# A change to a kernel

A Trainium2 kernel in raw Bass. Each change is traced through the code before it is run; then its result is given, and at the end why.

## The inputs

From the reference program:

~~~python
D_MODEL = 1024
BATCH = 1
SEQ = 1024
DEPTH = 2
N_MIXERS = 2
N_SB = (DEPTH + 1) // 2
N_MLA = DEPTH // 2
HEAD_DIM = 64
N_SB_HEADS = 12
N_MLA_HEADS = 12
MLA_Q_RANK = 768
MLA_KV_RANK = 256
MLA_NOPE = 64
MLA_ROPE = 32
MLA_QK = MLA_NOPE + MLA_ROPE
MLA_V = 64
N_MEM = 256
N_MEM_HEADS = 4
MEM_HEAD_DIM = 64
MEM_Q = N_MEM_HEADS * MEM_HEAD_DIM
MIX_WIDTH = N_SB_HEADS * HEAD_DIM + MEM_Q
SB_IN = 3 * N_SB_HEADS * HEAD_DIM + MEM_Q
MLA_IN = MLA_Q_RANK + MLA_KV_RANK + MLA_ROPE + MEM_Q
D_FF = -(-8 * D_MODEL // (3 * 256)) * 256
Q_BLOCK = 128
ROPE_THETA = 10000.0
EPS = 1e-6
kernel_name = "hybrid_stickbreak_mla_memory_swiglu"
_drawn_inputs = setup_inputs
def setup_inputs(seed: int = 0) -> dict:
    key = jax.random.key(seed)
    ks = iter(jax.random.split(key, 32))
    def w(shape, fan_in, extra=1.0):
        return jax.random.normal(next(ks), shape, jnp.float32) * (fan_in ** -0.5) * extra
    def gain(shape):
        return 1.0 + 0.05 * jax.random.normal(next(ks), shape, jnp.float32)
    res_scale = (2.0 * DEPTH) ** -0.5
    x = jax.random.normal(next(ks), (BATCH, SEQ, D_MODEL), jnp.float32)
    mem = jax.random.normal(next(ks), (BATCH, N_MEM, D_MODEL), jnp.float32)
    offset = jax.random.randint(next(ks), (BATCH, 1), 0, 1024, dtype=jnp.int32)
    positions = offset + jnp.arange(SEQ, dtype=jnp.int32)[None, :]
    return {
        "x": x,
        "mem": mem,
        "positions": positions,
        "ln_attn": gain((DEPTH, D_MODEL)),
        "w_out": w((DEPTH, MIX_WIDTH, D_MODEL), MIX_WIDTH, res_scale),
        "ln_mem": gain((DEPTH, D_MODEL)),
        "w_mem_kv": w((DEPTH, D_MODEL, 2 * MEM_Q), D_MODEL),
        "g_qn_mem": gain((DEPTH, MEM_HEAD_DIM)),
        "g_kn_mem": gain((DEPTH, MEM_HEAD_DIM)),
        "ln_ffn": gain((DEPTH, D_MODEL)),
        "w_ffn_gu": w((DEPTH, D_MODEL, 2 * D_FF), D_MODEL),
        "w_ffn_down": w((DEPTH, D_FF, D_MODEL), D_FF, res_scale),
        "sb_w_in": w((N_SB, D_MODEL, SB_IN), D_MODEL),
        "mla_w_in": w((N_MLA, D_MODEL, MLA_IN), D_MODEL),
        "mla_q_norm": gain((N_MLA, MLA_Q_RANK)),
        "mla_w_q_up": w((N_MLA, MLA_Q_RANK, N_MLA_HEADS * MLA_QK), MLA_Q_RANK),
        "mla_kv_norm": gain((N_MLA, MLA_KV_RANK)),
        "mla_w_kv_up": w((N_MLA, MLA_KV_RANK, N_MLA_HEADS * (MLA_NOPE + MLA_V)), MLA_KV_RANK),
        "mla_g_qn": gain((N_MLA, MLA_QK)),
        "mla_g_kn": gain((N_MLA, MLA_QK)),
    }
def setup_inputs(seed=0):
    import zlib
    import numpy as np
    out = dict(_drawn_inputs(seed))
    spreads = {}
    factors = {'ln_attn': 3.249,
     'ln_mem': 8.0,
     'g_qn_mem': 8.0,
     'g_kn_mem': 8.0,
     'mla_q_norm': 8.0,
     'mla_kv_norm': 8.0,
     'mla_g_qn': 8.0,
     'mla_g_kn': 8.0}
    for name, (base, spread) in spreads.items():
        noise = np.random.default_rng([zlib.crc32(name.encode()), seed]).standard_normal(out[name].shape)
        drawn = base * np.exp(spread * noise) if base else spread * noise
        out[name] = __import__('jax').numpy.asarray(drawn.astype(out[name].dtype))
    for name, factor in factors.items():
        out[name] = (out[name] * factor).astype(out[name].dtype)
    return out
~~~

## The kernel

This version passes the check below. Parts that the changes do not touch are left out, as marked.

~~~python
from contextlib import ExitStack
import concourse.bass as bass
import numpy as np
from concourse import mybir
P = 128
F32 = mybir.dt.float32
F32R = mybir.dt.float32r
I32 = mybir.dt.int32
ALU = mybir.AluOpType
ACT = mybir.ActivationFunctionType
AX = mybir.AxisListType.X
D = 1024
S = 1024
ND, NS = D // P, S // P
HALF = 512
# ... lines 16 to 19 left out
NOPE, ROPE = 64, 32
QK = NOPE + ROPE
Q_RANK, KV_RANK = 768, 256
# ... lines 23 to 27 left out
EPS = 1e-6
THETA = 10000.0
MASKED = -1e30
BASE = 16512
HT_AT = BASE
# ... lines 33 to 38 stand in the diff
    def __call__(self, name, shape, dtype=F32):
        size = int(np.prod(shape[1:])) * 4
        t = self.nc.alloc_sbuf_tensor_at(name, shape, dtype, offset=self.at)
        self.at += (size + 31) // 32 * 32
        assert self.at <= self.end, (name, self.at, self.end)
        return t
class Phase(ExitStack):
# ... lines 46 to 48 left out
    def semaphore(self, name):
        self.semaphores.append(self.nc.alloc_semaphore(name))
        return self.semaphores[-1]
# ... lines 52 to 56 left out
def as_f32(ap):
    return ap.bitcast(F32)
# ... lines 59 to 84 left out
def project_and_swiglu(nc, tag, k, x, x_dram, x_att, a_dram, ot_dram, w_out, gain, w_gu, w_down, psum, store_to, early):
    KB = 1024
    def place(name, at, shape, dtype=F32, base=WORK_AT, end=X_AT):
        return Memory(nc, base + int(at * KB), end)(f"{tag}_{name}", shape, dtype)
# ... lines 89 to 104 left out
    raw = [place(f"raw{s}", 20 + 8 * s, [P, ND, 2 * P]) for s in range(2)]
# ... lines 106 to 158 left out
    with Phase(nc) as ctx:
        sem = lambda n: ctx.semaphore(f"{tag}_{n}")
# ... lines 161 to 167 left out
        b_hi, b_lo = ([sem(f"b_{h}{n}") for n in range(7)] for h in ("hi", "lo"))
# ... lines 169 to 208 left out
        def _(sp):
            def load_gu(i, b):
                sp.dma_start(raw[b][:], gu_rows[:, :, bass.ds(i * 2 * P + b * FF, 2 * P)]).then_inc(gu_in[b], 16)
# ... lines 212 to 262 left out
            for name in ("s1", "s2", "s3", "s4"):
                sp.sem_inc(left_out[name], 16)
            def load_rows(q):
# ... lines 266 to 268 left out
                sp.dma_start(o_raw[q % 6][:], ot_dram[c * P:(c + 1) * P, r * HALF:(r + 1) * HALF]).then_inc(o_in[q % 6], 16)
# ... lines 270 to 404 left out
        def _(act):
# ... lines 406 to 529 left out
            for n, done, src in ((2, t2_made, t2), (4, t3_made, b12), (6, t4_made, b21)):
                for c in range(0, NH, 2):
                    act.wait_ge(done, c + 2)
# ... lines 533 to 570 left out
        def _(dve):
# ... lines 572 to 588 left out
                dve.tensor_tensor(moving[n]["lo"][:, c:c + chunks, :], src, as_f32(moving[n]["hi"][:, c:c + chunks, :]),
                                  ALU.subtract).then_inc(b_lo[n], chunks)
# ... lines 591 to 595 left out
            def lower_op(i, b, n):
                u = 2 * i + b
                dve.wait_ge(op_hi_done, PRODUCTS * u + n + 1)
                dve.tensor_tensor(op_lo[n][:], stationary(n, b), as_f32(op_hi[n][:]), ALU.subtract).then_inc(op_lo_done, 1)
# ... lines 600 to 688 left out
            for c in range(1, ND):
                dve.wait_ge(w_hi_done, w_split(c))
                dve.tensor_tensor(w_lo[c][:], w_raw[c % 2][:], as_f32(w_hi[c][:]), ALU.subtract).then_inc(w_lo_done, 1)
# ... lines 692 to 893 left out
class Attend:
    def __init__(self, nc, ctx, tag, mem, psum, k, jobs, keys_of, blocks_of, causal, scores, values, store,
                 rows_mem, ring, score_banks, out_banks=(6, 7), plan=None, extras={}, lag=1, wrap=False, low_mem=None,
                 query_scale=None):
        self.nc, self.k, self.jobs, self.causal, self.ring = nc, k, jobs, causal, ring
# ... lines 899 to 911 left out
        (self.scores_made, self.raw_max, self.nmax_done, self.exp_done, self.inv_done, self.rows_done,
         self.turned, self.hi_done, self.split_done, self.pv_made, self.tmp_done, self.out_done) = (
            ctx.semaphore(f"{tag}_{n}") for n in (
                "scores_made", "raw_max", "nmax_done", "exp_done", "inv_done", "rows_done", "turned",
                "hi_done", "split_done", "pv_made", "tmp_done", "out_done"))
        self.stored = [ctx.semaphore(f"{tag}_stored{s}") for s in range(2)]
# ... lines 918 to 950 left out
        self.opening, steps = steps, []
# ... lines 952 to 1014 left out
    def act(self, act, steps, turn=0, extra=None):
        for kind, *step in steps:
            if kind == "P":
                n, i = step
                s, keys = 4 * n + i, self.keys_of(4 * self.jobs[n % self.nj][1] + i)
                act.wait_ge(self.nmax_done, turn * self.ns + s + 1)
                if n >= self.ring:
                    act.wait_ge(self.turned, turn * self.nt + self.first[n - self.ring + 1])
# ... lines 1023 to 1044 left out
    def dve(self, dve, steps, turn=0, extra=None, ready=None):
        for kind, *step in steps:
            if kind == "S":
                n, i = step
                s, keys = 4 * n + i, self.keys_of(4 * self.jobs[n % self.nj][1] + i)
# ... lines 1050 to 1074 left out
            elif kind == "T":
# ... lines 1076 to 1078 left out
                dve.tensor_tensor(self.pt_lo[tau % self.np][:, c0:HALF], self.t_ps[tau % 2][:, c0:HALF],
                                  as_f32(self.pt_hi[tau % self.np][:, c0:HALF]), ALU.subtract).then_inc(self.split_done, 1)
# ... lines 1081 to 1093 left out
    def sync(self, sp, turn=0):
# ... lines 1095 to 1097 left out
    def finish(self, sp, turns=1):
# ... lines 1099 to 1108 left out
        def place(name, at, shape, dtype=F32, base=WORK_AT):
            return Memory(nc, base + int(at * KB), 229344)(f"{tag}_{name}", shape, dtype)
# ... lines 1111 to 1113 left out
        self.raw = [place(f"raw{n}", at, [P, 2, 2 * MEM_Q], F32, base) for n, (base, at) in enumerate(raws)]
        self.wkv_hi = [place(f"wkv_hi{n}", at, [P, 2, 2 * MEM_Q], F32R) for n, at in enumerate((52, 56, 60, 72))]
        self.wkv_lo = [place(f"wkv_lo{n}", at, [P, 2, 2 * MEM_Q], F32R) for n, at in enumerate((76, 80, 84, 88))]
        self.wq_raw = place("wq_raw", 44, [P, ND, MEM_Q])
# ... lines 1118 to 1123 left out
class EarlyMemory:
# ... lines 1125 to 1133 left out
    def load_weights(self, nc, sp, n):
        if n >= 3:
            sp.wait_ge(self.w_lo_done, n - 2)
        sp.dma_start(self.m.raw[n][:], self.rows[:, 2 * n:2 * n + 2, :]).then_inc(self.w_in[n], 16)
# ... lines 1138 to 1163 left out
    def upper_weights(self, act, n):
        act.wait_ge(self.w_in[n], 16)
        act.activation(self.m.wkv_hi[n][:], self.m.raw[n][:], ACT.Copy).then_inc(self.w_hi_done, 1)
    def lower_weights(self, pool, n):
        pool.wait_ge(self.w_hi_done, n + 1)
        pool.tensor_tensor(self.m.wkv_lo[n][:], self.m.raw[n][:], as_f32(self.m.wkv_hi[n][:]), ALU.subtract).then_inc(self.w_lo_done, 1)
# ... lines 1170 to 1187 left out
def memory_heads(nc, tag, k, m, early, x, x_dram, ln, mem_dram, ln_mem, w_kv, g_q, g_k, w_q, ht, psum, ot_dram, ahead, work):
    KB = 1024
    def place(name, at, shape, dtype=F32):
        return Memory(nc, WORK_AT + int(at * KB), X_AT)(f"{tag}_{name}", shape, dtype)
    NM = MEM // P
# ... lines 1193 to 1201 left out
    q_sq = [place(f"q_sq{s}", 16 + 2 * s, [P, HALF]) for s in range(2)]
# ... lines 1203 to 1212 left out
    with Phase(nc) as ctx:
        sem = lambda n: ctx.semaphore(f"{tag}_{n}")
        x_in = [sem(f"x_in{t}") for t in range(NS)] if x_dram is not None else None
        m_in, w_in, wq_in = [sem(f"m_in{t}") for t in range(NM)], [sem(f"w_in{n}") for n in range(4)], sem("wq_in")
# ... lines 1217 to 1239 left out
        def _(sp):
            if not early:
# ... lines 1242 to 1245 left out
                for n in range(4):
                    sp.dma_start(m.raw[n][:], kv_rows[:, 2 * n:2 * n + 2, :]).then_inc(w_in[n], 16)
# ... lines 1248 to 1252 left out
            sp.dma_start(m.wq_raw[:], q_rows).then_inc(wq_in, 16)
            sp.dma_start(gk[:], g_k.partition_broadcast(P)).then_inc(g_in, 16)
            with nc.allow_non_contiguous_dma("gains"):
                for a in range(2):
                    sp.dma_start(gq[a * HD:(a + 1) * HD, 0:1], g_q.unsqueeze(1)).then_inc(g_in, 16)
        @block.gpsimd
        def _(pool):
            if not early:
                constants.on_pool(pool)
                for n in range(4):
                    pool.wait_ge(w_hi_done, n + 1)
                    pool.tensor_tensor(m.wkv_lo[n][:], m.raw[n][:], as_f32(m.wkv_hi[n][:]), ALU.subtract).then_inc(w_lo_done, 1)
            pool.wait_ge(wq_hi_done, 1)
            pool.tensor_tensor(m.wq_lo[:], m.wq_raw[:], as_f32(m.wq_hi[:]), ALU.subtract).then_inc(wq_lo_done, 1)
        @block.scalar
        def _(act):
# ... lines 1269 to 1286 left out
            def queries(u):
# ... lines 1288 to 1291 left out
                act.activation(q_sq[u % 2][:], q_bank(u)[:], ACT.Square).then_inc(q_squared, 1)
# ... lines 1293 to 1304 left out
            if not early:
# ... lines 1306 to 1314 left out
                for n in range(4):
                    act.wait_ge(w_in[n], 16)
                    act.activation(m.wkv_hi[n][:], m.raw[n][:], ACT.Copy).then_inc(w_hi_done, 1)
# ... lines 1318 to 1322 left out
            act.wait_ge(wq_in, 16)
            if not early:
                act.wait_ge(w_lo_done, 4)
            act.activation(m.wq_hi[:], m.wq_raw[:], ACT.Copy).then_inc(wq_hi_done, 1)
# ... lines 1327 to 1343 left out
        def _(dve):
# ... lines 1345 to 1352 left out
            def lower_normed(g):
                for c in range(ND):
                    n = ND * g + c
                    dve.wait_ge(hi_done, n + 1)
                    dve.scalar_tensor_tensor(ht["lo"][:, c, group(g)], psum[(ND + n) % RING][:], m.gcol[:, c:c + 1],
                                             as_f32(ht["hi"][:, c, group(g)]), ALU.mult, ALU.subtract).then_inc(lo_done, 1)
            def queries(u):
                half, b = units[u]
                for a in range(2):
                    rows, others = slice(a * HD, (a + 1) * HD), slice((1 - a) * HD, (2 - a) * HD)
                    dve.wait_ge(q_hi, 2 * u + a + 1)
                    dve.scalar_tensor_tensor(q_st[others, 2 * b + a, group(half)], q_bank(u)[rows, :], gq[rows, 0:1],
                                             as_f32(q_st[rows, 2 * b + a, group(half)]), ALU.mult, ALU.subtract).then_inc(q_lo, 1)
# ... lines 1366 to 1387 left out
            for c in range(ND):
                dve.wait_ge(m_hi, c + 1)
                dve.scalar_tensor_tensor(mt["lo"][:, c, :], psum[c % RING][:, 0:MEM], m.mcol[:, c:c + 1],
                                         as_f32(mt["hi"][:, c, :]), ALU.mult, ALU.subtract).then_inc(m_lo, 1)
# ... lines 1392 to 1411 left out
            for a in range(2):
                dve.tensor_tensor(k_hl[:, 1, :, a, :], kk, as_f32(k_hl[:, 0, :, a, :]), ALU.subtract).then_inc(k_lo, 1)
# ... lines 1414 to 1502 left out
    mem = Memory(nc, WORK_AT + 40 * KB, WORK_AT + 71 * KB)
    with Phase(nc) as ctx:
# ... lines 1505 to 1510 left out
        sem = lambda n: ctx.semaphore(f"{tag}a_{n}")
# ... lines 1512 to 1607 left out
        def _(dve):
# ... lines 1609 to 1620 left out
            def lower(n):
                for j in range(2):
                    tau = 2 * n + j
                    dve.wait_ge(hi_done, tau + 1)
                    dve.tensor_tensor(pt_lo[tau % NP][:], t_ps[j][:], as_f32(pt_hi[tau % NP][:]), ALU.subtract).then_inc(split_done, 1)
# ... lines 1626 to 1644 left out
class Ahead:
    def __init__(self, raw, hi, lo, sources, at):
        self.raw, self.hi, self.lo, self.sources, self.at = raw, hi, lo, sources, at
        self.count = len(sources)
    def enter(self, ctx, tag):
        self.loaded = [ctx.semaphore(f"{tag}_loaded{n}") for n in range(self.count)]
        self.hi_done, self.lo_done = ctx.semaphore(f"{tag}_hi_done"), ctx.semaphore(f"{tag}_lo_done")
    def load(self, sp):
        for n in range(self.count):
            sp.dma_start(self.raw[n], self.sources[n]).then_inc(self.loaded[n], 16)
    def upper(self, act, n):
        act.wait_ge(self.loaded[n], 16)
        act.activation(self.hi[n], self.raw[n], ACT.Copy).then_inc(self.hi_done, 1)
# ... lines 1658 to 1660 left out
    def lower(self, pool, n):
        pool.wait_ge(self.hi_done, n + 1)
        pool.tensor_tensor(self.lo[n], self.raw[n], as_f32(self.hi[n]), ALU.subtract).then_inc(self.lo_done, 1)
class StickTiles:
    def __init__(self, nc, tag):
        def place(name, at, shape, dtype=F32):
            return Memory(nc, WORK_AT + int(at * 1024), 229344)(f"{tag}_{name}", shape, dtype)
# ... lines 1668 to 1670 left out
        self.raw = [place(f"raw{i}", 92 + 4 * i, [P, ND, P]) for i in range(3)]
# ... lines 1672 to 1713 left out
class FirstPair:
    UNITS = [("q", 1), ("k", 1), ("v", 1), ("q", 0), ("k", 0), ("v", 0)]
    def __init__(self, tiles, ahead, ht, bank):
        self.t, self.ahead, self.ht, self.bank = tiles, ahead, ht, bank
        self.pe_at = {3 + i: (i // 2, i % 2) for i in range(12)}
        self.dve_at = {4: [0], 6: [1], 7: ["h0"], 8: [2], 9: ["h1"], 10: [3], 11: ["h2"], 12: [4], 13: ["h3"], 14: [5]}
    def enter(self, ctx, tag):
        self.filled, self.emptied, self.split_hi, self.lowered = (
            ctx.semaphore(f"{tag}_{n}") for n in ("filled", "emptied", "split_hi", "lowered"))
    def pe(self, pe, at):
        if at in self.pe_at:
# ... lines 1725 to 1753 left out
class LatentKeys:
    def __init__(self, nc, tag, ahead, wk, ht, bank):
        KB = 1024
        self.ahead, self.wk, self.ht, self.bank, self.tag = ahead, wk, ht, bank, tag
# ... lines 1758 to 1761 left out
    def enter(self, ctx, tag):
        self.made, self.copied = ctx.semaphore(f"{tag}_k_made"), ctx.semaphore(f"{tag}_k_copied")
# ... lines 1764 to 1774 left out
        if at in self.pe_at:
            self.unit(pe, self.pe_at[at])
    def dve(self, dve, at):
        for t in self.dve_at.get(at, ()):
            dve.wait_ge(self.made, t + 1)
            dve.tensor_copy(self.k32[:, t, :], self.bank[:, 0:KV_RANK])
            dve.tensor_copy(self.k_rope[:, t, :], self.bank[:, KV_RANK:KV_RANK + ROPE]).then_inc(self.copied, 1)
def stick_breaking(nc, tag, k, w_in_dram, ht, psum, ot_dram, tiles):
    mem = Memory(nc, WORK_AT + 28 * 1024, WORK_AT + 71 * 1024)
    high = Memory(nc, WORK_AT + 75 * 1024, WORK_AT + 92 * 1024)
    q_st, k_hh, k_ll, v, stage = tiles.q_st, tiles.k_hh, tiles.k_ll, tiles.v, tiles.stage
    raw, w_hi, w_lo = tiles.raw, tiles.w_hi, tiles.w_lo
# ... lines 1787 to 1847 left out
    with Phase(nc) as ctx:
        sem = lambda n: ctx.semaphore(f"{tag}_{n}")
# ... lines 1850 to 1871 left out
        def _(sp):
            def load(i, g):
                sp.dma_start(raw[i][:], rows[:, :, g * P + i * SB_Q:g * P + i * SB_Q + P]).then_inc(w_in[i], 16)
            def store(g):
                for n, c in enumerate((1, 0)):
                    sp.wait_ge(out_done, 2 * g + n + 1)
                    sp.dma_start(ot_dram[g * P:(g + 1) * P, c * HALF:(c + 1) * HALF], o_out[n][:]).then_inc(stored[n], 16)
            for done, count in ((filled, F0 - 1), (emptied, F0 - 1), (split_hi, 1), (lowered, 3), (split_done, 1), (keys_hi, 2)):
                sp.sem_inc(done, count)
            for i in range(3):
                sp.sem_inc(w_in[i], 16)
                sp.sem_inc(w_hi_done[i], 1)
                sp.sem_inc(w_lo_done[i], 1)
# ... lines 1885 to 1895 left out
        def _(pool):
# ... lines 1897 to 1902 left out
            def step(t, g, last):
                x = NB * g + t
                if x < ALL:
# ... lines 1906 to 1908 left out
                    pool.tensor_tensor(run_lo[x % NR][:, f:HALF], run[x % NR][:, f:HALF],
                                       as_f32(run_hi[x % NR][:, f:HALF]), ALU.subtract).then_inc(run_split, 1)
# ... lines 1911 to 1920 left out
        def _(act):
            def upper(i, g):
                act.wait_ge(w_in[i], 16 * (g + 1))
                act.activation(w_hi[i][:], raw[i][:], ACT.Copy).then_inc(w_hi_done[i], 1)
# ... lines 1925 to 2161 left out
ROUND = 1.5 * 2.0**23
PI_IN = 3.1415925
def latent_weights(nc, tag):
    mem = Memory(nc, WORK_AT, WORK_AT + 27 * 1024)
# ... lines 2166 to 2172 stand in the diff
    pos_i, pos = over(f"{tag}_pos_i", [P, NS], I32), over(f"{tag}_pos", [P, NS])
    freq, gq, gk = over(f"{tag}_freq", [P, H]), over(f"{tag}_gq", [P, QK]), over(f"{tag}_gk", [P, ROPE])
    rows_tab = over(f"{tag}_rows_tab", [P, NS, P])
    ang, full, a, b, c, cos, sin = (over(f"{tag}_{n}", [P, NS, H]) for n in ("ang", "full", "a", "b", "c", "cos", "sin"))
    sq, kg = over(f"{tag}_sq", [P, NS, ROPE]), over(f"{tag}_kg", [P, NS, ROPE])
    q_sq, q_sum = ([over(f"{tag}_{n}{s}", [P, HALF]) for s in range(2)] for n in ("q_sq", "q_sum"))
    junk = over(f"{tag}_junk", [P, KV_RANK])
    ss, std, rstd = (over(f"{tag}_{n}", [P, NS]) for n in ("ss", "std", "rstd"))
    gcol, ones = over(f"{tag}_gcol", [P, NQ + NK]), over(f"{tag}_ones", [P, 2])
    k32, k_rope = keys.k32, keys.k_rope
    wq_raw, wq_hi, wq_lo = ring
    rows = w_dram.rearrange("(c p) n -> p c n", p=P)
    turns = [(g, c) for g in range(2) for c in range(NK)]
    units = [(b, half) for b in range(NQ) for half in range(2)]
    columns = lambda half: slice(half * HALF, (half + 1) * HALF)
    with Phase(nc) as ctx:
        sem = lambda n: ctx.semaphore(f"{tag}_{n}")
        wq_in = [sem(f"wq_in{s}") for s in range(2)]
        (g_in, rope_in, wq_hi_done, wq_lo_done, q_made, q_squared, q_hi, q_lo, q_summed, ss_made, k_squared, root, inverse, k_normed,
         turned, hi_done, lo_done, rope_done, sines, table_rows, table_made, table_out, made_ones) = (
# ... lines 2193 to 2198 stand in the diff
        def _(sp):
            def load(b):
                sp.dma_start(wq_raw[b % 2][:], rows[:, :, b * P:(b + 1) * P]).then_inc(wq_in[b % 2], 16)
            load(2)
            load(3)
            with nc.allow_non_contiguous_dma("gains and positions"):
                sp.dma_start(pos_i[:], positions.rearrange("b (t p) -> p (b t)", p=P)).then_inc(rope_in, 16)
                sp.dma_start(gcol[:, 0:NQ], gain_columns(q_gain)).then_inc(g_in, 16)
                sp.dma_start(gcol[:, NQ:], gain_columns(kv_gain)).then_inc(g_in, 16)
            sp.dma_start(gq[:], g_q.partition_broadcast(P)).then_inc(rope_in, 16)
            sp.dma_start(gk[:], g_k[NOPE:QK].partition_broadcast(P)).then_inc(rope_in, 16)
# ... lines 2210 to 2215 stand in the diff
                pool.wait_ge(wq_hi_done, b - 1)
                pool.tensor_tensor(wq_lo[b % 2][:], wq_raw[b % 2][:], as_f32(wq_hi[b % 2][:]), ALU.subtract).then_inc(wq_lo_done, 1)
            def add_squares(u):
                pool.wait_ge(q_squared, u + 1)
                if u >= 4:
                    pool.wait_ge(q_summed, u - 3)
                pool.tensor_tensor(q_sum[u % 2][:], q_sum[u % 2][:], q_sq[u % 2][:], ALU.add).then_inc(q_summed, 1)
            lower_weights(2)
            for u in range(2, 12):
# ... lines 2225 to 2230 stand in the diff
                count[0] += 1
                ins.then_inc(rope_done, 1)
                dve.wait_ge(rope_done, count[0])
            def lower_query(u):
                b, half = units[u]
                dve.wait_ge(q_hi, u + 1)
                dve.scalar_tensor_tensor(cq["lo"][:, b, columns(half)], psum[u % 4][:], gcol[:, b:b + 1],
                                         as_f32(cq["hi"][:, b, columns(half)]), ALU.mult, ALU.subtract).then_inc(q_lo, 1)
            def lower(n):
                g, c = turns[n]
                dve.wait_ge(hi_done, n + 1)
                dve.scalar_tensor_tensor(ckv["lo"][:, c, columns(g)], psum[6 + n % 2][:], gcol[:, NQ + c:NQ + c + 1],
                                         as_f32(ckv["hi"][:, c, columns(g)]), ALU.mult, ALU.subtract).then_inc(lo_done, 1)
# ... lines 2244 to 2293 left out
        def _(act):
            def upper_weights(b):
                act.wait_ge(wq_in[b % 2], 16 * ((b - 2) // 2 + 1))
                act.wait_ge(q_made, 2 * (b - 1))
                act.activation(wq_hi[b % 2][:], wq_raw[b % 2][:], ACT.Copy).then_inc(wq_hi_done, 1)
            def query(u):
# ... lines 2300 to 2303 left out
                act.activation((q_sum if b == 0 else q_sq)[u % 2][:], psum[u % 4][:], ACT.Square).then_inc(q_squared, 1)
                act.activation(cq["hi"][:, b, columns(half)], psum[u % 4][:], ACT.Copy, scale=gcol[:, b:b + 1]).then_inc(q_hi, 1)
                if half and b + 2 < NQ:
                    upper_weights(b + 2)
            def upper(n):
                g, c = turns[n]
                act.wait_ge(turned, n + 1)
                act.activation(ckv["hi"][:, c, columns(g)], psum[6 + n % 2][:], ACT.Copy,
                               scale=gcol[:, NQ + c:NQ + c + 1]).then_inc(hi_done, 1)
# ... lines 2313 to 2317 left out
            act.activation(std[:], ss[:], ACT.Sqrt, bias=k["eps"][:, 0:1], scale=1.0 / KV_RANK).then_inc(root, 1)
# ... lines 2319 to 2325 left out
                query(u)
                upper(u - 2)
            query(6)
            act.wait_ge(table_made, 1)
            for half in range(2):
# ... lines 2331 to 2336 stand in the diff
                b, half = units[u]
                if half == 0 and b >= 2:
                    pe.wait_ge(wq_lo_done, b - 1)
                if u >= 4:
                    pe.wait_ge(q_lo, u - 3)
                for c in range(ND):
                    last = product3(pe, psum[u % 4][:], wq_hi[b % 2][:, c, :], wq_lo[b % 2][:, c, :],
                                    ht["hi"][:, c, columns(half)], ht["lo"][:, c, columns(half)], c == 0, c == ND - 1)
# ... lines 2345 to 2367 left out
                query(u)
            pe.wait_ge(made_ones, 1)
            pe.wait_ge(table_out, 2)
            pe.wait_ge(q_summed, 10)
            for t in range(NS):
# ... lines 2373 to 2395 stand in the diff
    halves = [(h, half) for h in range(2) for half in range(2)]
    columns = lambda half: slice(half * HALF, (half + 1) * HALF)
    group = lambda n: slice(G // 2 * n, G // 2 * (n + 1))
    tiles = lambda n: slice(HT * n, HT * (n + 1))
    PARTS = ((0, 2), (2, 4), (4, 6))
    OPENING = ["kv 0", "kv 1", "kv 2", "kv 3", "q 0 0", "ksum 0", "q 0 1", "q 0 2", "knorm 0", "q 1 0", "q 1 1",
               "wk", "ksum 1", "q 1 2", "kturn 0", "ss 0", "knorm 1", "rq 0", "qnorm 0", "S", "S", "q 2 0", "q 2 1",
               "S", "kturn 1", "wq 0", "q 2 2", "q 3 0", "S", "S", "q 3 1", "S", "q 3 2", "S", "kturn 2", "ss 1",
               "wq 1", "rq 1", "kturn 3", "S", "v0", "qnorm 1"]
    extras = {0: ["q 0 0", "q 0 1"], 1: ["v1", "q 0 2"], 3: ["kv 0"], 4: ["kv 1"], 5: ["kv 2", "ksum 0"],
              6: ["kv 3", "knorm 0", "wk"], 7: ["q 1 0", "ksum 1", "q 1 1", "q 1 2", "knorm 1"], 8: ["ss 0", "rq 0"],
# ... lines 2407 to 2409 left out
    POOL_ORDER = ("v1", "ksq 0", "ksq 1", "krot 0", "qlo 0", "qlo 1", "krot 1", "qlo 2", "wq 0", "wq 1", "wk", "v0",
# ... lines 2411 to 2415 left out
    with Phase(nc) as ctx:
        def scores(pe, h, tile, out):
            rows, keys = slice(tile * P, (tile + 1) * P), (tile + 1) * P
# ... lines 2419 to 2428 left out
        sem = lambda n: ctx.semaphore(f"{tag}_{n}")
        (g_in, wk_in, wk_hi, wk_lo, kv_made, kv_out, k_squared, k_sums, k_logs, k_guess, k_chain, k_scale, k_normed, k_rope_done, k_turned, k_hi,
         k_split, q_made, q_scaled, q_squared, q_hi, q_split, ss_made, ss_out, ss_turned, q_chain, q_read, q_logs, q_guess, q_scale,
         v_hi, v_split, made_ones) = (
            sem(n) for n in ("g_in", "wk_in", "wk_hi", "wk_lo", "kv_made", "kv_out", "k_squared", "k_sums", "k_logs", "k_guess", "k_chain",
# ... lines 2434 to 2436 left out
        wq_in, wq_hi, wq_lo = ([sem(f"{n}{h}") for h in range(2)] for n in ("wq_in", "wq_hi", "wq_lo"))
# ... lines 2438 to 2440 left out
        opening = []
        for s in OPENING:
            if s == "S":
                row = next(n for n, r in enumerate(at_.opening) if n and r[0] == "S" or n == len(at_.opening) - 1)
                row = row if at_.opening[row][0] == "S" else row + 1
                opening += at_.opening[:row]
                at_.opening = at_.opening[row:]
            else:
                opening.append(("X", s))
        opening += at_.opening
# ... lines 2451 to 2454 left out
        def _(sp):
            def load_keys(g):
                sp.dma_start(wk_raw[:], k_rows[:, :, bass.ds(g * 2 * P, 2 * P)]).then_inc(wk_in, 16)
            def load_queries(h, g):
                sp.dma_start(wq_raw[h][:], q_rows[:, :, bass.ds(g * 2 * QK + h * QK, QK)]).then_inc(wq_in[h], 16)
            def load(g):
                for h in range(2):
                    sp.wait_ge(wq_lo[h], g)
                    load_queries(h, g)
# ... lines 2464 to 2472 stand in the diff
            load(1)
            with sp.Fori(0, PAIRS - 2) as g:
                load(g + 2)
                at_.sync(sp, g)
            for h in range(2):
                sp.wait_ge(wq_lo[h], PAIRS)
                load_queries(h, PAIRS - 1)
            sp.wait_ge(wk_lo, PAIRS)
            load_keys(PAIRS - 1)
# ... lines 2482 to 2485 left out
        def _(pool):
            def lower_values(h, n):
                pool.wait_ge(v_hi, n + 1)
                pool.tensor_tensor(v[:, h, :, HD:], v_head(h), as_f32(v[:, h, :, 0:HD]), ALU.subtract).then_inc(v_split, 1)
            def lower_keys(g):
                pool.wait_ge(wk_hi, g + 1)
                pool.tensor_tensor(wk["lo"][:], wk_raw[:], as_f32(wk["hi"][:]), ALU.subtract).then_inc(wk_lo, 1)
            def lower_queries(h, g):
                hi, lo, raw = wq["hi"][h], wq["lo"][h], wq_raw[h]
# ... lines 2495 to 2504 left out
            def rotate_keys(n, g):
                pool.wait_ge(k_scale, 2 * g + n + 1)
                for a in range(2):
                    pool.tensor_tensor(k4[:, tiles(n), :, NOPE + a * ROPE:NOPE + (a + 1) * ROPE],
                                       k_rot[:, tiles(n), :].unsqueeze(2).broadcast_to([P, HT, 2, ROPE]),
                                       rk[:, group(n)].rearrange("p (t h) -> p t h", h=2).unsqueeze(3).broadcast_to([P, HT, 2, ROPE]),
                                       ALU.mult).then_inc(k_rope_done, 1)
            def lower_scaled(n, g):
                h, half = halves[n]
                pool.wait_ge(q_hi, 4 * g + n + 1)
                pool.tensor_tensor(qt["lo"][:, h, columns(half)], q32[:, h, columns(half)], as_f32(qt["hi"][:, h, columns(half)]), ALU.subtract).then_inc(q_split, 1)
            def step(what, g):
# ... lines 2517 to 2524 left out
                    lower_queries(int(n), g + 1)
                elif kind == "wk":
                    lower_keys(g + 1)
                elif kind == "v0":
# ... lines 2529 to 2535 stand in the diff
                if what != "v1":
                    step(what, 0)
            with pool.Fori(1, PAIRS - 1) as g:
                for what in POOL_ORDER:
                    step(what, g)
            for what in POOL_ORDER:
                if what not in ("wq 0", "wq 1", "wk"):
# ... lines 2543 to 2545 left out
        def _(act):
            def upper_keys(g):
                act.wait_ge(kv_made, NS // 2 * g)
                act.wait_ge(wk_in, 16 * (g + 1))
                act.activation(wk["hi"][:], wk_raw[:], ACT.Copy).then_inc(wk_hi, 1)
            def upper_queries(h, g):
                hi, raw = wq["hi"][h], wq_raw[h]
                act.wait_ge(q_made, 4 * g - (2 if h == 0 else 0))
                act.wait_ge(wq_in[h], 16 * (g + 1))
# ... lines 2555 to 2559 left out
            def prepare(act, what, g):
# ... lines 2561 to 2571 left out
                elif kind == "q" and n[1] == "2":
# ... lines 2573 to 2578 left out
                    act.activation(q_sq[half][:], bank_of(unit, g)[:], ACT.Square).then_inc(q_squared, 1)
                    act.activation(qt["hi"][:, h, columns(half)], q32[:, h, columns(half)],
                                   ACT.Copy).then_inc(q_hi, 1)
                elif kind == "ss":
                    h = int(n[0])
                    act.wait_ge(ss_made, 2 * g + h + 1)
                    act.activation(q_sq[0][:], bank_of(what, g)[:], ACT.Copy).then_inc(ss_out, 1)
# ... lines 2586 to 2589 left out
                elif kind == "kturn":
# ... lines 2591 to 2593 left out
                    act.activation(kt["hi"][:, h, columns(half)], bank_of(what, g)[:], ACT.Copy,
# ... lines 2595 to 2597 left out
                elif kind == "wk":
# ... lines 2599 to 2607 left out
            def guess(n, g, made, dev, ln, y, logs, guessed):
                act.wait_ge(made, 2 * g + n + 1)
                act.activation(ln[:, group(n)], dev[:, group(n)], ACT.Ln).then_inc(logs, 1)
                act.wait_ge(logs, 2 * g + n + 1)
                act.activation(y[:, group(n)], ln[:, group(n)], ACT.Exp, scale=-0.5).then_inc(guessed, 1)
# ... lines 2613 to 2620 stand in the diff
                for n in range(2):
                    src, dst = slice(QK - (n + 1) * H, QK - n * H), slice(QK + n * H, QK + (n + 1) * H)
                    last = act.activation(wq["hi"][h][:, :, dst], wq_raw[h][:, :, src], ACT.Copy)
                last.then_inc(wq_hi[h], 1)
            act.wait_ge(g_in, 16)
            at_.act(act, opening, 0, lambda act, what, g: prepare(act, what, 0))
# ... lines 2627 to 2631 left out
        def _(dve):
            def inverse_root(n, g, guessed, dev, y, a, b, out, chain, count, done):
# ... lines 2634 to 2639 left out
                dve.scalar_tensor_tensor(out[:, one], b[:, one], 1.5, y[:, one], ALU.add, ALU.mult).then_inc(done, 1)
            def prepare(dve, what, g):
# ... lines 2642 to 2663 left out
                elif kind == "rq":
# ... lines 2665 to 2667 left out
                    dve.tensor_tensor(q_dev[:, group(h)].rearrange("p (a i) -> p a i", a=2), src,
                                      q_eps[:].rearrange("p (a i) -> p a i", a=2), ALU.add).then_inc(q_read, 1)
# ... lines 2670 to 2674 left out
                elif kind == "kturn":
# ... lines 2676 to 2679 left out
                    dve.scalar_tensor_tensor(kt["lo"][:, h, cols], bank_of(what, g)[:], gcol[:, 0:1],
                                             as_f32(kt["hi"][:, h, cols]), ALU.mult, ALU.subtract).then_inc(k_split, 1)
# ... lines 2682 to 2685 left out
            dve.memset(ones[QK:P, :], 0.0).then_inc(made_ones, 1)
# ... lines 2687 to 2692 left out
        def _(pe):
# ... lines 2694 to 2716 left out
            def prepare(pe, what, g):
                kind, n = what.split()[0], what.split()[1:]
                if kind == "kv":
                    u = int(n[0])
                    if u == 0:
                        pe.wait_ge(wk_lo, g + 1)
# ... lines 2723 to 2780 left out
def build(nc, a, out):
    with ExitStack() as ctx:
        banks = ctx.enter_context(nc.psum_tensor("banks", [P, 8, HALF], F32))
        psum = {b: banks[:, b, :] for b in range(8)}
        psum["pair"] = [banks[:, 2 * i:2 * i + 2, :].rearrange("p a b -> p (a b)") for i in range(2)]
        x_mid = nc.dram_tensor("x_mid", (S, D), F32, kind="Internal").ap()
        ot_dram = nc.dram_tensor("attention_out_t", (D, S), F32, kind="Internal").ap()
        x_att = nc.dram_tensor("x_att", (S, D), F32, kind="Internal").ap()
        a_dram = nc.dram_tensor("hidden_rows", (7 * FF // 2, HALF), F32, kind="Internal").ap()
        k, mem = {}, Memory(nc, CONST_AT, WORK_AT)
# ... lines 2791 to 2793 left out
        mem = Memory(nc, WORK_AT, X_AT)
        for n in ("strict", "causal", "upper", "lower"):
            k["tmp_" + n] = mem("tmp_" + n, [P, P])
        mem = Memory(nc, HT_AT, CONST_AT)
        ht = {h: mem(f"ht_{h}", [P, ND, S], F32R) for h in ("hi", "lo")}
# ... lines 2799 to 2801 left out
        for layer in range(DEPTH):
# ... lines 2803 to 2807 left out
            if layer == 0:
# ... lines 2809 to 2811 left out
                work = FirstPair(tiles, ahead, ht, psum[7])
            else:
                weights = latent_weights(nc, f"{tag}i")
                place = lambda n, at, dt=F32: Memory(nc, WORK_AT + at * 1024, 229344)(f"{tag}i_{n}", [P, ND, P], dt)
                wq_ring = ([place(f"wq_raw{i}", 92 + 4 * i) for i in range(2)], [place(f"wq_hi{i}", 100 + 4 * i, F32R) for i in range(2)],
                           [place(f"wq_lo{i}", 108 + 4 * i, F32R) for i in range(2)])
                ahead = Ahead(*([t[:, c, :] for c in range(ND)] + [w[:] for w in ws] for t, ws in zip(weights, wq_ring)),
                              [chunks[:, c, Q_RANK:Q_RANK + KV_RANK + ROPE] for c in range(ND)] +
                              [chunks[:, :, b * P:(b + 1) * P] for b in range(2)],
                              {0: range(4), 1: range(4, 8), 3: [8], 5: [9]})
                work = LatentKeys(nc, f"{tag}i", ahead, weights, ht, psum[7])
            memory_heads(nc, f"{tag}m", k, memory[layer], layer > 0, x, x_dram if layer == 0 else None, a["ln_attn"][layer], a["mem"][0], a["ln_mem"][layer], a["w_mem_kv"][layer], a["g_qn_mem"][layer],
                         a["g_kn_mem"][layer], w_in[:, q_mem_at:], ht, psum, ot_dram, ahead, work)
            if layer == 0:
                stick_breaking(nc, f"{tag}s", k, w_in, ht, psum, ot_dram, tiles)
            else:
                mem = Memory(nc, WORK_AT, 229344)
                cq = {h: mem(f"cq_{h}", [P, Q_RANK // P, S], F32R) for h in ("hi", "lo")}
                ckv = {h: mem(f"ckv_{h}", [P, KV_RANK // P, S], F32R) for h in ("hi", "lo")}
# ... lines 2831 to 2841 stand in the diff
                               EarlyMemory(memory[1], a["mem"][0], a["w_mem_kv"][1], a["ln_attn"][1], a["ln_mem"][1])
                               if layer == 0 else None)
_INS = ["x", "mem", "positions", "ln_attn", "w_out", "ln_mem", "w_mem_kv", "g_qn_mem", "g_kn_mem", "ln_ffn", "w_ffn_gu",
        "w_ffn_down", "sb_w_in", "mla_w_in", "mla_q_norm", "mla_w_q_up", "mla_kv_norm", "mla_w_kv_up", "mla_g_qn",
        "mla_g_kn"]
def kernel(**inputs):
# ... lines 2848 to 2857 left out
    out = nc.dram_tensor("out_0_dram", (1, S, D), F32, kind="ExternalOutput").ap()
# ... lines 2859 to 2861 left out
~~~

## The check

Each version is built for the chip and then run in the instruction-level simulator with its race detector on. The run must end, and the outputs must be finite and agree with the reference within bounds. A version can fail by a data race, a semaphore race, a deadlock, NaN or inf, wrong values, a read of memory that it has not written, or a refusal by the build. The simulator fills memory that was never written with NaN and refuses most reads of bytes that still belong to an earlier tile.

## Change 1, to the kernel above

~~~diff
--- before.py
+++ after.py
@@ -33,6 +33,8 @@
 CONST_AT = HT_AT + 2 * ND * S * 4
 WORK_AT = CONST_AT + 5 * 1024
 X_AT = 229344 - NS * D * 4
+OPENING_AT = WORK_AT + 116 * 1024 + 128
+OPENING_END = OPENING_AT + 10752
 class Memory:
     def __init__(self, nc, at, end):
         self.nc, self.at, self.end = nc, at, end
@@ -2166,7 +2168,7 @@
     width = KV_RANK + ROPE
     return (mem(f"{tag}_wk_raw", [P, ND, width]), mem(f"{tag}_wk_hi", [P, ND, width], F32R),
             mem(f"{tag}_wk_lo", [P, ND, width], F32R))
-def latent_inputs(nc, tag, k, w_dram, q_gain, kv_gain, positions, g_q, g_k, ht, cq, ckv, table, k_rot, k_ss, q_eps, at, psum, keys, ring):
+def latent_inputs(nc, tag, k, w_dram, q_gain, kv_gain, positions, g_q, g_k, ht, cq, ckv, table, k_rot, k_ss, q_eps, at, psum, keys, ring, opening, w_q_up, w_kv_up):
     H = ROPE // 2
     NQ, NK = Q_RANK // P, KV_RANK // P
     over = Memory(nc, at, WORK_AT + 92 * 1024)
@@ -2193,6 +2195,9 @@
             sem(n) for n in ("g_in", "rope_in", "wq_hi_done", "wq_lo_done", "q_made", "q_squared", "q_hi", "q_lo", "q_summed",
                              "ss_made", "k_squared", "root", "inverse", "k_normed", "turned", "hi_done", "lo_done", "rope_done",
                              "sines", "table_rows", "table_made", "table_out", "made_ones"))
+        opening_in = [ctx.semaphore(f"{tag}_opening_in{n}") for n in range(3)]
+        opening_hi, opening_lo = ctx.semaphore(f"{tag}_opening_hi"), ctx.semaphore(f"{tag}_opening_lo")
+        wk_raw, wk_hi, wk_lo, wq_first = opening
         block = ctx.enter_context(nc.Block())
         count, angles_ready = [0], []
         @block.sync
@@ -2210,6 +2215,12 @@
             for b in range(4, NQ):
                 sp.wait_ge(wq_lo_done, b - 3)
                 load(b)
+            sp.dma_start(wk_raw[:], w_kv_up.rearrange("(c p) n -> p c n", p=P)[:, :, 0:2 * P]).then_inc(opening_in[0], 16)
+            for h in range(2):
+                sp.dma_start(wq_first[h][:], w_q_up.rearrange("(c p) n -> p c n", p=P)[:, :, h * QK:(h + 1) * QK]
+                             ).then_inc(opening_in[1 + h], 16)
+            for n in range(3):
+                sp.wait_ge(opening_in[n], 16)
         @block.gpsimd
         def _(pool):
             def lower_weights(b):
@@ -2225,6 +2236,9 @@
                 add_squares(u)
                 if u % 2 and u // 2 + 2 < NQ:
                     lower_weights(u // 2 + 2)
+                if u == 9:
+                    pool.wait_ge(opening_hi, 1)
+                    pool.tensor_tensor(wk_lo[:], wk_raw[:], as_f32(wk_hi[:]), ALU.subtract).then_inc(opening_lo, 1)
         @block.vector
         def _(dve):
             def then(ins):
@@ -2331,6 +2345,9 @@
                 act.activation(table[:, half * HALF:(half + 1) * HALF], psum[4 + half][:], ACT.Copy).then_inc(table_out, 1)
             for u in range(7, 12):
                 query(u)
+                if u == 9:
+                    act.wait_ge(opening_in[0], 16)
+                    act.activation(wk_hi[:], wk_raw[:], ACT.Copy).then_inc(opening_hi, 1)
         @block.tensor
         def _(pe):
             def query(u):
@@ -2373,23 +2390,26 @@
                 last = pe.matmul(psum[4][:, 2 * t:2 * t + 2], q_sum[t // 4][:, t % 4 * P:(t % 4 + 1) * P], ones[:], start=True,
                                  stop=True, skip_group_check=True)
             last.then_inc(ss_made, 1)
-def latent_heads(nc, tag, k, w_q_up, w_kv_up, g_k, cq, ckv, table, k_rot, k_ss, q_eps, at, psum, ot_dram):
+def latent_heads(nc, tag, k, w_q_up, w_kv_up, g_k, cq, ckv, table, k_rot, k_ss, q_eps, at, psum, ot_dram, opening):
     mem = Memory(nc, at, 229344)
     low = Memory(nc, HT_AT, CONST_AT)
     NQ, NK = Q_RANK // P, KV_RANK // P
     G, HT, H = NS * 2, NS // 2, ROPE // 2
     wq = {n: [mem(f"{tag}_wq_{n}{h}", [P, NQ, P], F32R) for h in range(2)] for n in ("hi", "lo")}
-    wk = {n: mem(f"{tag}_wk_{n}", [P, NK, 2 * P], F32R) for n in ("hi", "lo")}
-    wq_raw, wk_raw = [mem(f"{tag}_wq_raw{h}", [P, NQ, QK]) for h in range(2)], mem(f"{tag}_wk_raw", [P, NK, 2 * P])
+    wk_raw, wq_raw, wk = opening[0], opening[3], {"hi": opening[1], "lo": opening[2]}
     k32 = mem(f"{tag}_k32", [P, G, P])
     qt = {"hi": mem(f"{tag}_qt_hi", [P, 2, S], F32R)}
     q32 = Memory(nc, mem.at, 229344)(f"{tag}_q32", [P, 2, S])
     qt["lo"] = mem(f"{tag}_qt_lo", [P, 2, S], F32R)
-    kt = {n: mem(f"{tag}_kt_{n}", [P, 2, S], F32R) for n in ("hi", "lo")}
-    q_sq = [mem(f"{tag}_q_sq{s}", [P, HALF]) for s in range(2)]
+    kt = {"hi": mem(f"{tag}_kt_hi", [P, 2, S], F32R)}
+    q_sq = [mem(f"{tag}_q_sq0", [P, HALF])]
     q_dev, q_ln, q_y, q_a, q_b, rq = (mem(f"{tag}_{n}", [P, G]) for n in ("q_dev", "q_ln", "q_y", "q_a", "q_b", "rq"))
     k_dev, k_ln, k_y, k_a, k_b, rk = (mem(f"{tag}_{n}", [P, G]) for n in ("k_dev", "k_ln", "k_y", "k_a", "k_b", "rk"))
     gcol, ones = mem(f"{tag}_gcol", [P, 1]), mem(f"{tag}_ones", [P, HD])
+    assert mem.at <= OPENING_AT
+    mem = Memory(nc, OPENING_END, 229344)
+    kt["lo"] = mem(f"{tag}_kt_lo", [P, 2, S], F32R)
+    q_sq.append(mem(f"{tag}_q_sq1", [P, HALF]))
     v32 = low(f"{tag}_v32", [P, G, HD])
     v = low(f"{tag}_v", [P, 2, NS, 2 * HD], F32R)
     q_rows, k_rows = w_q_up.rearrange("(c p) n -> p c n", p=P), w_kv_up.rearrange("(c p) n -> p c n", p=P)
@@ -2464,9 +2484,8 @@
                 sp.wait_ge(wk_lo, g)
                 load_keys(g)
             at_.begin(sp)
-            load_keys(0)
-            for h in range(2):
-                load_queries(h, 0)
+            for done, n in ((wk_in, 16), (wk_hi, 1), (wk_lo, 1), (wq_in[0], 16), (wq_in[1], 16)):
+                sp.sem_inc(done, n)
             sp.wait_ge(made_ones, 1)
             with nc.allow_non_contiguous_dma("gains"):
                 sp.dma_start(gcol[0:NOPE, 0:1], g_k[0:NOPE].unsqueeze(1)).then_inc(g_in, 16)
@@ -2529,7 +2548,6 @@
                     lower_values(0, 2 * g)
                 elif kind == "v1":
                     lower_values(1, 2 * g - 1)
-            lower_keys(0)
             lower_queries(0, 0)
             lower_queries(1, 0)
             for what in POOL_ORDER:
@@ -2613,8 +2631,6 @@
             def extra(act, what, g):
                 prepare(act, what, g + 1)
             act.preload_act_table_set("natural_log_exp_and_others")
-            act.wait_ge(wk_in, 16)
-            act.activation(wk["hi"][:], wk_raw[:], ACT.Copy).then_inc(wk_hi, 1)
             for h in range(2):
                 act.wait_ge(wq_in[h], 16)
                 act.activation(wq["hi"][h][:, :, 0:QK], wq_raw[h][:], ACT.Copy)
@@ -2831,11 +2847,14 @@
                 k_rot = mem("k_rot", [P, NS, ROPE])
                 k_ss, q_eps = mem("k_ss", [P, NS]), mem("q_eps", [P, NS])
                 table = mem("rope_table", [P, S])
+                place = Memory(nc, OPENING_AT, OPENING_END)
+                opening = [place(f"{tag}a_wk_{n}", [P, KV_RANK // P, 2 * P], dt) for n, dt in (("raw", F32), ("hi", F32R), ("lo", F32R))]
+                opening.append([place(f"{tag}a_wq_raw{h}", [P, Q_RANK // P, QK]) for h in range(2)])
                 latent_inputs(nc, f"{tag}i", k, w_in[:, 0:q_mem_at], a["mla_q_norm"][0], a["mla_kv_norm"][0],
                               a["positions"], a["mla_g_qn"][0], a["mla_g_kn"][0], ht, cq, ckv, table, k_rot,
-                              k_ss, q_eps, mem.at, psum, work, wq_ring)
+                              k_ss, q_eps, mem.at, psum, work, wq_ring, opening, a["mla_w_q_up"][0], a["mla_w_kv_up"][0])
                 latent_heads(nc, f"{tag}a", k, a["mla_w_q_up"][0], a["mla_w_kv_up"][0], a["mla_g_kn"][0],
-                             cq, ckv, table, k_rot, k_ss, q_eps, mem.at, psum, ot_dram)
+                             cq, ckv, table, k_rot, k_ss, q_eps, mem.at, psum, ot_dram, opening)
             project_and_swiglu(nc, f"{tag}f", k, x, x_dram, x_att, a_dram, ot_dram, a["w_out"][layer], a["ln_ffn"][layer],
                                a["w_ffn_gu"][layer], a["w_ffn_down"][layer], psum,
                                x_mid if layer == 0 else out.rearrange("b s d -> (b s) d"),
~~~

### Trace

1. Hunks in order.
   - Constants `OPENING_AT` and `OPENING_END` are added.
   - `latent_inputs` gains `opening` and two weight arguments, plus the semaphores `opening_in[0..2]`, `opening_hi` and `opening_lo`.
   - SP there gets three loads and three waits. Pool gets a subtract at u == 9. Act gets a copy after `query(9)`.
   - `latent_heads` takes wk_raw, wk hi/lo and wq_raw from `opening`, and `kt["lo"]` and `q_sq[1]` move above `OPENING_END`.
   - SP's first loads become `sem_inc` of wk_in, wk_hi, wk_lo and wq_in. Pool's `lower_keys(0)` and Act's first wk copy go.
   - `build` allocates the tiles and passes them on.

2. Size of the new window. Each wk tile is 2*256*4 = 2048 bytes, so three take 6144. Each wq_raw is 6*96*4 = 2304, so two take 4608. The sum is 10752, exactly `OPENING_END - OPENING_AT`, and every size is a multiple of 32. The assertion in `Memory` allows equality.

3. Does the lower part of `latent_heads` stay below the window? WORK_AT = 16512+65536+5120 = 87168, so OPENING_AT = 206080 and OPENING_END = 216832. The printed allocations before `at` are cq 49152, ckv 16384, k_rot 1024, k_ss and q_eps 64, and table 4096, so `at` = 157888. Then:
   - wq 12288 reaches 170176, and k32 reaches 178368.
   - qt hi reaches 186560, and qt lo (q32 aliased) reaches 194752.
   - kt hi reaches 202944, and q_sq0 reaches 204992.
   - Twelve 64-byte tiles reach 205760, gcol 205792, and ones 206048.

   That is 32 below OPENING_AT, so `assert mem.at <= OPENING_AT` holds. Above the window, kt lo reaches 225024 and q_sq1 227072, against 229344. The old end was 227040, so only 32 bytes of later room are lost. Whether a left-out allocation needs those 32 bytes is not shown.

4. Who else owns 206080 to 216832 in the inputs phase? The ring `wq_lo1` ends at WORK_AT+116*1024 = 205952, below the window. `over` ends at +92 KiB, and cq, ckv and table end at 157888. The x region (from 196576) overlaps, but the ring's lo tiles at +108 KiB already sit in that region, and the old heads code overwrote it too. One tile is unresolved: `keys.k32` (8192 bytes) and `keys.k_rope` (1024), placed in left-out lines and live during this phase. Room exists for 9216 bytes between 216832 and 229344 (12512 free), so a clear place is possible. Nothing printed puts them in the window. The deciding line is left out.

5. Could the new loads start too soon? SP issues them after `wq_lo_done` reaches 2. The window's earlier users belonged to an earlier Phase, and no printed tile of this one touches it. The three loads have one semaphore each, each awaited at 16, so no partial count of one DMA is completed by another. The Trainium skill's DMA page states that only the full 16 means all data landed, and the code waits for that.

6. Can the new waits form a cycle? `load(4)` needs wq_lo_done 1 and `load(5)` needs 2. Pool makes those with `lower_weights(2)` and then `lower_weights(3)` at u = 3, fed by Act's `upper_weights(3)` after query 3. The opening loads follow, long before query 9. Act's loop `range(7, 12)` meets u == 9, waits for opening_in[0] and raises opening_hi to 1. Pool at u = 9 has finished `add_squares(9)`, skips `lower_weights` (9//2+2 = 6, not < 6), and waits for opening_hi. Act needs nothing from Pool between query 9 and that copy. Afterwards u = 10 and 11 continue, and PE's `q_summed` 10 is still reached (u = 2..11). No cycle appears.

7. Does the new Pool subtract read what it should? wk_raw is loaded by DMA, Act waits for the full 16, and Pool waits for opening_hi from that same Act copy, so both inputs are ordered. All operands are in SBUF, so the Pool rule against PSUM is kept. The output is F32R, as in the old subtract.

8. `opening_lo` is awaited by nobody. Is wk_lo finished when the next phase's PE reads it? The final `q_lo` increments (u = 8..11) also have no printed wait at their counts, since PE's `q_lo, u - 3` reaches only 8 at u = 11, yet cq lo is read in the next phase. The block boundary therefore orders completed engine writes across phases, and wk_lo ends at the same boundary. The wq_raw DMAs do not rely on this, because SP waits for them explicitly.

9. Counts in `latent_heads`. SP sets wk_in = 16, wk_hi = 1, wk_lo = 1 and each wq_in = 16, the values the removed code produced.
   - g = 0: PE at `kv 0` waits for wk_lo 1 and reads tiles completed last phase. Act's wq copies wait for wq_in 16.
   - g = 1: `load(1)` sees wk_lo 1 and loads wk_raw, whose phase-one readers are finished. Act's `upper_keys(1)` waits for kv_made 4 and wk_in 32, then makes wk_hi 2. Pool waits for wk_hi 2 and makes wk_lo 2.
   - Last pair: `wk_lo, PAIRS` was PAIRS with the old Pool start and still is.

10. Can SP's increment meet Act's or Pool's on the same semaphore? Act's first wk_hi increment needs wk_in 32, whose DMA SP issues after all the `sem_inc`. Pool's follows Act's. So the setters are ordered. wq_hi and wq_lo keep their single setters, and `load(1)` waits for wq_lo[h] 1 before overwriting wq_raw.

11. Do overwrites of wk hi/lo still respect PE? `upper_keys(1)` waits for kv_made 4, after PE's first key products, and Pool's write of lo follows through wk_hi 2. The removed wait `wk_in, 16` guarded only the removed copy.

12. Names: `{tag}a_wk_raw`, `_hi`, `_lo` and `{tag}a_wq_raw{h}` replace the names removed from `latent_heads`, so none doubles. `q_sq` is a list holding index 0, then 1 by append, before use. `kt["lo"]` is set before use, and `opening[3]` is the wq pair. The new slices match `load_keys(0)` and `load_queries(h, 0)`: columns 0:256, and h*96 to (h+1)*96.

13. Weighing. Sizes fit, every replaced count matches, and each first read has a writer. The riskiest new access is the early DMA into 206080..216832, closed against every printed tile by `wq_lo` ending at 205952. What remains is the unseen place of `keys.k32` and any small unseen allocation after q_sq1. The forecast is a pass.

Verdict before the run: it passes the check (chance of passing: 80 in 100).

### Result

The version passed the check. It also gave the right result on a Trainium2 chip.

## Why change 1 passed

A near version failed with a data race:

~~~text
RaceCondition: Single-core race (core 0)
READ(l1a_wq_raw1_13738) without proper synchronization with prior op WRITE(l1a_gcol_14431) which is DVE instruction #1381, but this READ is only synchronized with DVE instructions through #1380.
Prior Instruction I-15421 : DVE Memset out=[dt.float32@l1a_gcol_14431_set:[[1, 128], [1, 1]]] mode=Const constant=1065353216  update:S[l1a_made_ones]++1
Current Instruction I-14704 : ACT Activation wait:S[l1a_wq_in1]>=16 out=[dt.float32r@l1a_wq_hi1_14408_set:[[768, 128], [128, 6], [1, 96]]] in=[dt.float32@l1a_wq_raw1_13738_set:[[576, 128], [1, 576]], 0, 1, 0] func=ActivationFunctionType.Copy 
~~~

From that version to this one:

~~~diff
--- before.py
+++ after.py
@@ -34,4 +34,6 @@
 WORK_AT = CONST_AT + 5 * 1024
 X_AT = 229344 - NS * D * 4
+OPENING_AT = WORK_AT + 116 * 1024 + 128
+OPENING_END = OPENING_AT + 10752
 class Memory:
     def __init__(self, nc, at, end):
@@ -2400,9 +2402,13 @@
     q32 = Memory(nc, mem.at, 229344)(f"{tag}_q32", [P, 2, S])
     qt["lo"] = mem(f"{tag}_qt_lo", [P, 2, S], F32R)
-    kt = {n: mem(f"{tag}_kt_{n}", [P, 2, S], F32R) for n in ("hi", "lo")}
-    q_sq = [mem(f"{tag}_q_sq{s}", [P, HALF]) for s in range(2)]
+    kt = {"hi": mem(f"{tag}_kt_hi", [P, 2, S], F32R)}
+    q_sq = [mem(f"{tag}_q_sq0", [P, HALF])]
     q_dev, q_ln, q_y, q_a, q_b, rq = (mem(f"{tag}_{n}", [P, G]) for n in ("q_dev", "q_ln", "q_y", "q_a", "q_b", "rq"))
     k_dev, k_ln, k_y, k_a, k_b, rk = (mem(f"{tag}_{n}", [P, G]) for n in ("k_dev", "k_ln", "k_y", "k_a", "k_b", "rk"))
     gcol, ones = mem(f"{tag}_gcol", [P, 1]), mem(f"{tag}_ones", [P, HD])
+    assert mem.at <= OPENING_AT
+    mem = Memory(nc, OPENING_END, 229344)
+    kt["lo"] = mem(f"{tag}_kt_lo", [P, 2, S], F32R)
+    q_sq.append(mem(f"{tag}_q_sq1", [P, HALF]))
     v32 = low(f"{tag}_v32", [P, G, HD])
     v = low(f"{tag}_v", [P, 2, NS, 2 * HD], F32R)
@@ -2842,5 +2848,5 @@
                 k_ss, q_eps = mem("k_ss", [P, NS]), mem("q_eps", [P, NS])
                 table = mem("rope_table", [P, S])
-                place = Memory(nc, WORK_AT + 117 * 1024, WORK_AT + 128 * 1024)
+                place = Memory(nc, OPENING_AT, OPENING_END)
                 opening = [place(f"{tag}a_wk_{n}", [P, KV_RANK // P, 2 * P], dt) for n, dt in (("raw", F32), ("hi", F32R), ("lo", F32R))]
                 opening.append([place(f"{tag}a_wq_raw{h}", [P, Q_RANK // P, QK]) for h in range(2)])
~~~

The weak point is the prefetched tiles staying intact from `latent_inputs` until `latent_heads` reads them. In the near version `place` began at `WORK_AT + 117 * 1024` = 206976, putting `wq_raw1` at 215424 to 217728. The heads tiles ran on without a gap through `kt` lo and both `q_sq`, so `gcol` lay at 216000 to 216032, inside `wq_raw1`. The message names that pair: the DVE memset of `l1a_gcol` against the Act copy that reads `l1a_wq_raw1` and waits only on `l1a_wq_in1`. The preloaded count of 16 in `wq_in[1]` says nothing about DVE. Other tiles overlapped too: `kt` lo (202944 to 211136) crossed the key tiles.

Here `OPENING_AT` is 206080. The tiles below it end at 206048, kept so by `assert mem.at <= OPENING_AT`. `Memory(nc, OPENING_END, 229344)` then places `kt["lo"]` and `q_sq[1]` from 216832 to 227072. `Memory` ends the window at `OPENING_END`. No printed heads tile in this region shares bytes with the prefetched ones.

The deciding rule, shown by code and message: two tiles at fixed addresses must not share bytes while both are live there, and bytes may be reused only where the new write is ordered behind the last read of the old tile, for example by a wait or a block boundary. The counts given by `sp.sem_inc` equal those that the removed first load, copy and subtract produced.

The trace in hindsight. The forecast was right. Step 3 decided it, summing to 206048 against 206080 and placing the upper tiles past 216832. Step 13 gives the early DMA as the riskiest access, while the near version broke on heads tiles laid over the prefetch, the place that step 3 had already closed. Step 4 left the place of `keys.k32` and `keys.k_rope` open, and step 3 left open any later allocation; the pass settles that neither faults the check. Step 8 inferred the ordering at the block boundary from unawaited `q_lo` counts, with the Phase lines left out; the simulator pass agrees, and the chip run gave the right result.

To carry over. When a load is moved into an earlier phase and its first waits become preset counts, list every tile placed by address in both phases and add the bytes up, because the preset count orders no write to those bytes in the later phase.
